# A change to a kernel

A Trainium2 kernel in Tile. Each change is traced through the code before it is run; then its result is given, and at the end why.

## The inputs

From the reference program:

~~~python
D_MODEL = 2048
BATCH = 1
SEQ = 256
DEPTH = 1
GRID_W = 64
GM_GROUPS = 8
GM_HEAD = 128
GM_WIDTH = GM_GROUPS * GM_HEAD
CHUNK = 128
NA_HEADS = 16
NA_HEAD_DIM = 64
NA_WIDTH = NA_HEADS * NA_HEAD_DIM
NA_KR = 8
NA_KC = 16
N_BRANCH = 2
IN_COLS = 2 * GM_WIDTH + 3 * NA_WIDTH + N_BRANCH * D_MODEL
D_FF = 5504
CONV_W = 3
RMS_EPS = 1e-6
LN_EPS = 1e-5
NEG_INF = -1e30
kernel_name = "hybrid_gmlp_natten_convffn_encoder"
_drawn_inputs = setup_inputs
def setup_inputs(seed: int = 0) -> dict:
    key = jax.random.key(seed)
    ks = jax.random.split(key, 17)
    f32 = jnp.float32
    n = lambda k, s: jax.random.normal(k, s, f32)
    return {
        "x": n(ks[0], (BATCH, SEQ, D_MODEL)),
        "norm_mix": 1.0 + 0.1 * n(ks[1], (DEPTH, D_MODEL)),
        "w_in": n(ks[2], (DEPTH, D_MODEL, IN_COLS)) * D_MODEL ** -0.5,
        "gm_ln_g": 1.0 + 0.1 * n(ks[3], (DEPTH, GM_WIDTH)),
        "gm_ln_b": 0.01 * n(ks[4], (DEPTH, GM_WIDTH)),
        "gm_w_s": n(ks[5], (DEPTH, GM_GROUPS, CHUNK, CHUNK)) * CHUNK ** -0.5,
        "gm_b_s": 1.0 + 0.1 * n(ks[6], (DEPTH, GM_GROUPS, CHUNK)),
        "na_rpb": 0.5 * n(ks[7], (DEPTH, NA_HEADS, 2 * NA_KR - 1, 2 * NA_KC - 1)),
        "w_branch": n(ks[8], (DEPTH, GM_WIDTH + NA_WIDTH, D_MODEL)) * GM_WIDTH ** -0.5,
        "w_out": n(ks[9], (DEPTH, D_MODEL, D_MODEL)) * D_MODEL ** -0.5,
        "norm_ffn": 1.0 + 0.1 * n(ks[10], (DEPTH, D_MODEL)),
        "w_up": n(ks[11], (DEPTH, D_MODEL, 2 * D_FF)) * D_MODEL ** -0.5,
        "conv_k": n(ks[12], (DEPTH, CONV_W, 2 * D_FF)) * CONV_W ** -0.5,
        "conv_b": 0.01 * n(ks[13], (DEPTH, 2 * D_FF)),
        "w_down": n(ks[14], (DEPTH, D_FF, D_MODEL)) * D_FF ** -0.5,
        "norm_final": 1.0 + 0.1 * n(ks[15], (D_MODEL,)),
    }
def setup_inputs(seed=0):
    import zlib
    import numpy as np
    out = dict(_drawn_inputs(seed))
    spreads = {}
    factors = {'gm_ln_b': 8.0, 'conv_b': 8.0}
    for name, (base, spread) in spreads.items():
        noise = np.random.default_rng([zlib.crc32(name.encode()), seed]).standard_normal(out[name].shape)
        drawn = base * np.exp(spread * noise) if base else spread * noise
        out[name] = __import__('jax').numpy.asarray(drawn.astype(out[name].dtype))
    for name, factor in factors.items():
        out[name] = (out[name] * factor).astype(out[name].dtype)
    return out
~~~

## The kernel

This version passes the check below. Parts that the changes do not touch are left out, as marked.

~~~python
from contextlib import ExitStack
import concourse.bass as bass
import concourse.tile as tile
from concourse import mybir
from concourse._compat import with_exitstack
from concourse.masks import make_identity
F32 = mybir.dt.float32
F32R = mybir.dt.float32r
AF = mybir.ActivationFunctionType
OP = mybir.AluOpType
AX = mybir.AxisListType
PSUM = bass.MemoryType.PSUM
T = 256
D = 2048
NT = T // 128
KD = D // 128
GMW = 1024
GMG = 8
HEADS = 16
NAW = 1024
DFF = 5504
NF = DFF // 128
IN_COLS = 2 * GMW + 3 * NAW + 2 * D
U0, V0, Q0, K0, VA0, GA0, GB0 = 0, 1024, 2048, 3072, 4096, 5120, 7168
RPB_R, RPB_C = 15, 31
NEG = -1e30
ROWS = T // 64
NBLK = 4
WIN = 32
WIN0 = (0, 8, 24, 32)
UNION = 40
HPG = 4
RUN = (ROWS - 1) * RPB_C + WIN
RMS_EPS = 1e-6
LN_EPS = 1e-5
LOAD_AHEAD = 7
SPLIT_AHEAD = 3
WAKE = (9, 8)
V_QUADS, V_ORDER = ((5, 6), (0, 1, 6, 7, 8, 9, 10, 11, 12, 13, 2, 3, 4, 5, 14, 15))
VA_QUADS, VA_ORDER = ((2, 4, 6), (6, 7, 0, 1, 2, 3, 10, 11, 4, 5, 14, 15, 12, 13, 8, 9))
X_TURN = ((0, 0), (3, 1), (1, 2), (4, 2), (5, 3), (2, 4), (6, 6), (7, 9))
SPLIT_TO = (3, 4, 4, 7, 8, 8, 11, 12, 12)
STATS_AT, NORM_AT, LN_AT, WS_AT, LATE_AT, ATTN_AT = (7, 15, 31, 31, 33, 2)
LOAD_WS, LOAD_LN, LOAD_LATE = (13, (21, 16, 17), 14)
GELU_AT = (21, 18)
X_SUMS = ((1, 3, 4), (2, 6, 9), (6, 18, 19))
GATE_PAIRS = (2, 4, 6)
GATE_QUADS = ((2, 4, 6), (1, 3, 5))
GATE_ORDER = (tuple(range(16)), (0, 1, 4, 5, 2, 3, 8, 9, 6, 7, 12, 13, 10, 11, 14, 15))
OUT_PAIRS = (3, 5)
OUT_QUADS = ((3, 5), (1, 3))
# ... lines 52 to 58 stand in the diff
    nc = tc.nc
    ctx.enter_context(tc.manual_schedule())
    def pool(name, side="left", bufs=1, space=None):
        kw = {} if space is None else {"space": space}
        st = ExitStack()
        p = st.enter_context(tc.tile_pool(name=name, bufs=bufs, side=side, reuse_waits="tile", **kw))
        return p, st
    def keep(name, side="left", bufs=1, space=None):
        p, st = pool(name, side, bufs, space)
        ctx.push(st)
        return p
    psum = keep("psum", bufs=8, space=PSUM)
    const = keep("const")
    wpool = keep("weights")
    tmp = keep("tmp")
    hpool = keep("hT")
    ypool, y_st = pool("yT", "right")
    junk = tmp.tile([128, 512], F32, name="junk")
    def bank():
        return psum.tile([128, 512], F32, name="bank")
    pieces = []
    def plan(src, row0, nk, blocks):
        first = len(pieces)
        for k in range(0, nk, 2):
            pieces.append((src, row0 + k * 128, min(2, nk - k), blocks, 128 * src.shape[-1]))
        return first
    def plan_wide(src, row0, order, c0):
        first = len(pieces)
        for k in order:
            pieces.append((src, row0 + k * 128, 2, (c0, 512, 1, 0), 512))
        return first
    raw, split_t = {}, {}
    whole, units = {}, {}
# ... lines 92 to 94 left out
    def load_to(n):
        while n_loaded[0] < min(n, len(pieces)):
# ... lines 97 to 101 left out
            src, r0, kn, (c0, cn, nb, cs), step = pieces[i]
            w = wpool.tile([128, 2, 512], F32, name="wraw", bufs=LOAD_AHEAD)
            ld = src.shape[-1]
            if i == 0:
                for k in range(kn):
                    nc.sync.dma_start(w[:, k, :cn], src[r0:r0 + 128, c0 + k * step:c0 + k * step + cn])
            elif nb == 1:
                nc.sync.dma_start(
                    w[:, :kn, :cn],
                    bass.AP(tensor=src.tensor, offset=src.offset + r0 * ld + c0,
                            ap=[[ld, 128], [step, kn], [1, cn]]))
            else:
                for b in range(nb):
                    nc.sync.dma_start(
                        w[:, :kn, b * cn:(b + 1) * cn],
                        bass.AP(tensor=src.tensor, offset=src.offset + r0 * ld + c0 + b * cs,
# ... lines 118 to 121 left out
    def split_to(n):
        while n_split[0] < min(n, len(pieces)):
            i = n_split[0]
            n_split[0] += 1
            src, r0, kn, (c0, cn, nb, cs), step = pieces[i]
            w = raw.pop(i)
# ... lines 128 to 146 left out
    def at(i, f):
        tasks.setdefault(i, []).append(f)
    cur = [0]
    def run_tasks(i):
        while tasks.get(i):
            tasks[i].pop(0)()
    def begin(i):
        cur[0] = i
# ... lines 155 to 164 left out
    def natural(src, row0, nk, c0, cn, acts, done):
        n0 = plan(src, row0, nk, (c0, cn, 1, 0))
        return ("nat", n0, nk, cn, acts, done)
    def stationary(src, row0, nk, c0, cn, nb, cs, acts, done):
        n0 = plan(src, row0, nk, (c0, cn, nb, cs))
        return ("ws", n0, nk, cn * nb, acts, done)
    def spread_products(g, ps, i, h, l):
        kind, n0, nk, m, acts, done = g
        k0 = 2 * (i - n0)
        def high(k):
            for b, p in enumerate(ps):
                nc.tensor.matmul(p, h[:, k - k0, b * 128:(b + 1) * 128], acts(k), start=k == 0, stop=k == nk - 1)
        def low(k):
            for b, p in enumerate(ps):
                nc.tensor.matmul(p[:, :T], l[:, k - k0, b * 128:(b + 1) * 128], acts(k)[:, 0, :],
# ... lines 180 to 185 left out
        if len(lows) == 4 or last:
            while lows:
                lows.pop(0)()
        if last:
            high(nk - 1)
    def products(g, ps, i, b, h, l):
        kind, n0, nk, m, acts, done = g
        k0 = 2 * (i - n0)
        for kk in range(min(2, nk - k0)):
            k = k0 + kk
            a = acts(k)
            st, sp = k == 0, k == nk - 1
            p = ps[b][:, :m]
            xh = a[:, 0, b * 128:(b + 1) * 128]
            xl = a[:, 1, b * 128:(b + 1) * 128]
            nc.tensor.matmul(p, xh, h[:, kk, :m], start=st, stop=False)
            nc.tensor.matmul(p, xl, h[:, kk, :m], start=False, stop=False)
            nc.tensor.matmul(p, xh, l[:, kk, :m], start=False, stop=sp)
    lows = []
    def run_group(g, by_block=0):
        kind, n0, nk, m, acts, done = g
        nblk = NT if kind == "nat" else m // 128
        n1 = n0 + (nk + 1) // 2
        ps = None
        for i in range(n0, n1 - by_block):
            begin(i)
            h, l = split_t.pop(i)
            if ps is None:
                ps = [bank() for _ in range(nblk)]
            if kind == "ws":
                spread_products(g, ps, i, h, l)
                continue
            for b in range(nblk):
                products(g, ps, i, b, h, l)
        if not by_block:
            done(ps, n1)
            return
        for b in range(nblk):
            for i in range(n1 - by_block, n1):
                if b == 0:
# ... lines 226 to 232 stand in the diff
            i = n0 + 2 * q
# ... lines 234 to 248 stand in the diff
        at(j, lambda: act_sums_split(box, room, name))
    def triple(p, x, h, l, st, sp):
        xh, xl = x
# ... lines 252 to 290 stand in the diff
        P = C = None
        def x_of(k, t):
            a = acts(k)
            return a[:, 0, t * 128:(t + 1) * 128], a[:, 1, t * 128:(t + 1) * 128]
        def plain(i, t, c):
            h, l = split_t[i]
            triple(C[t][c], x_of(order[i - n0], t), h[:, c], l[:, c], i == n0, i == n1 - 1)
        for i in range(n0, n1 - tail):
            begin(i)
            q, r = divmod(i - n0, 2)
            if C is None:
                c = [bank() for _ in range(4)]
                C = [c[:2], c[2:]]
            if q not in quads:
                for t, c in ((0, 0), (0, 1), (1, 0), (1, 1)) if i > 1 else ((0, 0), (1, 0), (0, 1), (1, 1)):
                    plain(i, t, c)
                split_t.pop(i)
                continue
            st, sp = q == quads[0], q == quads[-1]
            k, k1 = order[2 * q:2 * q + 2]
            if r == 0:
                if st:
                    P = [bank() for _ in range(4)]
                (h0, l0), (h1, l1) = split_t[i], split_t[i + 1]
                triple(P[0], x_of(k, 0), h0[:, 0], l0[:, 0], st, sp)
                triple(C[0][0], x_of(k1, 0), h1[:, 0], l1[:, 0], False, False)
                triple(C[0][1], boxes[q]["acts"]["s"][3], h1[:, 1], l1[:, 1], False, False)
                split_t.pop(i)
# ... lines 319 to 327 stand in the diff
        if not tail:
            done[1](C, n1)
            return
        for t in range(NT):
            for c in range(2):
                for i in range(n1 - tail, n1):
                    if t == 0 and c == 0:
                        begin(i)
                    plain(i, t, c)
                done[1](C, t, c)
    def finish_tasks():
        i = cur[0] + 1
        while any(tasks.values()):
            run_tasks(i)
            i += 1
    ident = const.tile([128, 128], F32)
    make_identity(nc, ident)
    xin, xin_st = pool("xin")
    xs = xin.tile([128, NT, D], F32)
    def load_x(c0, n):
        nc.sync.dma_start(xs[:, :, c0:c0 + n],
                          bass.AP(tensor=x.tensor, offset=x.offset + c0, ap=[[D, 128], [128 * D, NT], [1, n]]))
    def rows(src, off, n):
        return bass.AP(tensor=src.tensor, offset=src.offset + off, ap=[[128, n], [1, 128]])
    def vec_T(name, src, off, n, dst, queue=None):
        t = xin.tile([n, 128], F32, name=name)
        def load():
            (queue or nc.sync).dma_start(t, rows(src, off, n))
        def go():
            p = bank()
            nc.tensor.transpose(p[:, :n], t, ident[:n, :n])
            nc.vector.tensor_copy(dst, p[:, :n])
        return load, go
    gmix = const.tile([128, KD], F32)
    gffn = const.tile([128, KD], F32)
    ck = const.tile([128, 4, 2 * NF], F32)
# ... lines 364 to 366 left out
    def load_ws():
        nc.sync.dma_start(ws_raw, bass.AP(tensor=w_s.tensor, offset=w_s.offset,
# ... lines 369 to 379 left out
    late = [vec_T("gf_rows", norm_ffn, 0, KD, gffn)]
    for j in range(3):
        late.append(vec_T(f"ck_rows{j}", conv_k, j * 2 * DFF, 2 * NF, ck[:, j, :]))
    late.append(vec_T("cb_rows", conv_b, 0, 2 * NF, ck[:, 3, :]))
# ... lines 384 to 404 left out
    def split_pair(p, dsts, gs):
        for kk in range(2):
            nc.scalar.activation(dsts[kk][:, 0, :], p[:, kk * T:(kk + 1) * T], AF.Copy,
                                 scale=1.0 if gs is None else gs[:, kk:kk + 1])
        for kk in range(2):
            hi, lo, v = dsts[kk][:, 0, :].bitcast(F32), dsts[kk][:, 1, :], p[:, kk * T:(kk + 1) * T]
            if gs is None:
                nc.vector.tensor_sub(lo, v, hi)
            else:
                nc.vector.scalar_tensor_tensor(lo, v, gs[:, kk:kk + 1], hi, op0=OP.mult, op1=OP.subtract)
    def split_plain(p, dst):
        nc.scalar.activation(dst[:, 0, :], p, AF.Copy)
        nc.vector.tensor_sub(dst[:, 1, :], p, dst[:, 0, :].bitcast(F32))
    def new_pair(p, name):
        t = p.tile([128, 2, 2, T], F32R, name=name)
        pair_of[p, name] = t
        return [t[:, kk] for kk in range(2)]
    xT, pair_of = [], {}
    for c in range(KD // 2):
        xT += new_pair(hpool, f"h{c}")
    x_pairs = [pair_of[hpool, f"h{c}"] for c in range(KD // 2)]
    def x_chunk(c):
        p = bank()
        for kk in range(2):
            k = c * 2 + kk
            for t in range(NT):
                nc.tensor.transpose(p[:, kk * T + t * 128:kk * T + (t + 1) * 128],
                                    xs[:, t, k * 128:(k + 1) * 128], ident)
        split_pair(p, xT[2 * c:2 * c + 2], gmix[:, 2 * c:2 * c + 2])
    yT = []
    first_rooms = ("t13", "t24", "h13", "h24", "l13", "l24", "s0", "s1", "s2")
    def first_room(name, dt):
        return ypool.tile([128, 2, 512], dt, name=f"y{first_rooms.index('t13' if name == 'f' else name)}")
    def open_y():
        for k in range(KD // 2):
            yT.extend(new_pair(ypool, f"y{k}"))
        ypool.tile([128, Y_GAP // 4], F32, name="gap")
    groups = []
    st1 = {}
    gm_pool = {}
    def post_sums(P, x, spare):
# ... lines 446 to 459 stand in the diff
            gm_pool["v4"] = [[v[t][:, c * 512:(c + 1) * 512] for c in range(2)] for t in range(NT)]
            post_sums(P, gm_pool["v4"], junk)
        at(i + 1, go)
    def ev_v(ps, i):
        add_sums(ps, gm_pool["v4"])
        su = gm_pool["sum"] = const.tile([128, NT], F32, name="vsum")
        def gelu(t):
            v = gm_pool["v"][t]
            nc.scalar.activation(v, v, AF.Gelu_apprx_tanh, scale=st1["r"][:, t:t + 1], accum_out=su[:, t:t + 1])
        for t in range(NT):
            at(GELU_AT[t], lambda t=t: gelu(t))
        at(LN_AT, ln_stats)
    def ln_stats():
        i = cur[0]
        nm = const.tile([128, NT], F32, name="nmu")
        s2 = const.tile([128, NT], F32, name="vs2")
        s4 = const.tile([128, NT, 2], F32, name="vs4")
        nr = const.tile([128, NT], F32, name="nmr")
        su = gm_pool["sum"]
        nc.vector.tensor_scalar(nm, su, -1.0 / GMW, None, op0=OP.mult)
        box = {}
        def squares(t):
            for c in range(2):
                nc.scalar.activation(junk, gm_pool["v"][t][:, c * 512:(c + 1) * 512], AF.Square,
                                     bias=nm[:, t:t + 1], accum_out=s4[:, t, c:c + 1])
        def scale():
            nc.vector.tensor_add(s2, s4[:, :, 0], s4[:, :, 1])
            box["r"] = rstd("ln", s2, GMW, LN_EPS)
            nc.vector.tensor_mul(nr, nm, box["r"])
        def normal(t):
            v = gm_pool["v"][t]
            nc.scalar.activation(v, v, AF.Identity, scale=box["r"][:, t:t + 1], bias=nr[:, t:t + 1])
# ... lines 492 to 501 left out
    def ev_u(j):
        def done(ps, i):
# ... lines 504 to 506 left out
            us = combine(ps)
# ... lines 508 to 515 left out
        return done
    def combine(ps):
        outs = []
        bs = []
        for p in ps:
# ... lines 521 to 526 left out
    def mix(g):
# ... lines 528 to 535 left out
        split_plain(y, yT[g])
    at_pool = {}
    def ev_va_sums(P, i):
        def go():
            va = at_pool["va"] = [first_room(n, F32) for n in ("t13", "t24")]
            at_pool["va4"] = [[v[:, c] for c in range(2)] for v in va]
            post_sums(P, at_pool["va4"], junk)
        at(i + 1, go)
    def ev_va(ps, i):
        add_sums(ps, at_pool["va4"])
# ... lines 546 to 549 left out
        def windows(r):
            for b in range(NBLK):
                c0 = (r % 2) * 64 + WIN0[b]
                nc.gpsimd.dma_start(at_pool["v"][r * WIN:(r + 1) * WIN, b, :],
                                    va[r // 2][c0:c0 + WIN].rearrange("p a b -> p (a b)"))
# ... lines 555 to 562 left out
    def ev_qk(j):
        def done(ps, i):
            a = combine(ps)
            rows_of = (slice(0, 64), slice(64, 128))
            def spread(b):
# ... lines 568 to 573 left out
                for s in range(2):
                    own, oth = rows_of[s], rows_of[1 - s]
                    qs = A.tile([128, T], F32R, name=f"qs{s}")
                    ks = A.tile([128, T], F32R, name=f"ks{s}")
                    nc.scalar.activation(packed(qs[own]), in_blocks(q[own]), AF.Copy)
                    nc.scalar.activation(ks[own], k[own], AF.Copy)
                    nc.scalar.activation(ks[oth], k[own], AF.Copy)
                    nc.vector.tensor_sub(packed(qs[oth]), in_blocks(q[own]), packed(qs[own]).bitcast(F32))
                    nc.vector.tensor_sub(KL[s][own], k[own], ks[own].bitcast(F32))
# ... lines 583 to 588 left out
        return done
    def bias_start(i, g):
        A = at_pool["p"]
        runs = []
        def load(b, r):
# ... lines 594 to 596 left out
            nc.gpsimd.dma_start(
                runs[t][half * 64 + r:half * 64 + 64:ROWS, :, :RUN],
                bass.AP(tensor=rpb.tensor,
                        offset=rpb.offset + (g * HPG * RPB_R + ROWS + r) * RPB_C + WIN0[b] - 16 * b,
                        ap=[[1, 16], [RPB_R * RPB_C, HPG], [1, RUN]]))
        def keep_window(b):
            t, half = divmod(b, 2)
            own = slice(half * 64, (half + 1) * 64)
            bias = at_pool["bias", g][own, t]
            low = {0: 7, NBLK - 1: 23}.get(b, 15)
            high = {0: 22, NBLK - 1: 38}.get(b, 30)
# ... lines 608 to 610 left out
            def select(dst, src, n, side):
                sign, base, k0, k1 = side
                nc.gpsimd.affine_select(out=dst[:, :, k0:k1], in_=src[:, :, k0:k1] if src is dst else src,
                                        pattern=[[0, n], [4 * sign, k1 - k0]], compare_op=OP.is_ge, fill=NEG,
                                        base=base + 4 * sign * k0, channel_multiplier=sign)
            for h in range(HPG):
                run = runs[t][own, h]
                select(bias[:, h].rearrange("p (i k) -> p i k", k=WIN),
                       bass.AP(tensor=run.tensor, offset=run.offset, ap=[run.ap[0], [RPB_C, ROWS], [1, WIN]]),
# ... lines 620 to 631 left out
    def attend(hp, i):
        A = at_pool["p"]
        box = {}
        def scores():
            Q, K, KL = at_pool.pop(("qk", hp))
            pp = [bank() for _ in range(2)]
            for s in range(2):
                for t in range(NT):
                    o = pp[s][:, t * ROWS * UNION:(t + 1) * ROWS * UNION].rearrange("p (r c) -> p r c", r=ROWS)
                    c, k0 = slice(t * 128, (t + 1) * 128), WIN0[2 * t]
                    for n, k in enumerate((K[s], KL[s])):
# ... lines 643 to 646 left out
            for s in range(2):
                for half in range(2):
                    own = slice(half * 64, (half + 1) * 64)
                    v = pp[s][own, :NT * ROWS * UNION].rearrange("p (t r c) -> p t r c", t=NT, c=UNION)
                    nc.vector.scalar_tensor_tensor(
                        sc[own, s].rearrange("p t (r c) -> p t r c", c=WIN), v[:, :, :, half * 8:half * 8 + WIN], 0.125,
                        bias[own, :, (2 * hp + s) % HPG].rearrange("p t (r c) -> p t r c", c=WIN),
# ... lines 654 to 657 left out
            box.update(p=sc, mx=mx, sm=sm)
            if hp % 2 and hp < HEADS // 2 - 1:
                bias_start(cur[0] + 1, hp // 2 + 1)
        def soft():
            sc, mx, sm = box["p"], box["mx"], box["sm"]
# ... lines 663 to 667 left out
        def weigh():
            sc, sm = box["p"], box["sm"]
# ... lines 670 to 672 left out
        def turn():
            sc = box["p"]
# ... lines 675 to 681 left out
            box["pT"] = pT
        def apply():
            pT = box["pT"]
# ... lines 685 to 691 left out
            at_pool["done"] = at_pool.get("done", 0) + 1
# ... lines 693 to 698 left out
        at(i + 5, turn)
# ... lines 700 to 703 left out
    def ev_gate(br, j):
        def done(ps, i):
# ... lines 706 to 708 left out
            for t in range(NT):
                nc.scalar.activation(g[:, t, :], ps[t], AF.Sigmoid, scale=st1["r"][:, t:t + 1])
        return done
    def ev_gate_sums(br):
        def done(P, i):
            def go():
                gate_tile(br)
                mg["x", br] = [[mg["t", br][:, t, c * 512:(c + 1) * 512] for c in range(2)] for t in range(NT)]
                post_sums(P, mg["x", br], junk)
            at(i + 1, go)
        return done
    def ev_gate_wide(br):
        def done(ps, i):
            g = mg["t", br]
            add_sums(ps, mg["x", br])
# ... lines 724 to 729 left out
        return done
    def ev_branch(br, j):
        def done(ps, i):
            g = mg[br, j]
            for t in range(NT):
                nc.vector.tensor_mul(g[:, t, :], ps[t], g[:, t, :])
            if br == 1:
                for t in range(NT):
                    nc.vector.tensor_add(g[:, t, :], g[:, t, :], mg[0, j][:, t, :])
                at(i + 2, lambda: turn_m(j))
        return done
    def open_m(half):
        p, mg["m_st", half] = pool(f"mT{half}")
        for c in range(half * 4, half * 4 + 4):
            mg["mT"] += new_pair(p, f"m{c}")
            mg["pairs"].append(pair_of[p, f"m{c}"])
    mg["mT"], mg["pairs"] = [], []
    def turn_m(j):
        if j == 2:
            open_m(1)
        g = mg[1, j]
        for k2 in range(2):
            p = bank()
            for kk in range(2):
                c = k2 * 2 + kk
                for t in range(NT):
                    nc.tensor.transpose(p[:, kk * T + t * 128:kk * T + (t + 1) * 128],
                                        g[:, t, c * 128:(c + 1) * 128], ident)
            k = j * 4 + k2 * 2
            split_pair(p, mg["mT"][k:k + 2], None)
    rs = {}
    def ev_sums(j, room):
        def done(P, i):
            x2 = rs["x2"]
            p1, p5, p6, p7 = P
            x11, x12, x21, x22 = (x2[:, t, c * 512:(c + 1) * 512] for t in range(2) for c in (j, j + 1))
            m = {}
            def first_half():
                ab, cd = room("t13", F32), room("t24", F32)
# ... lines 769 to 782 stand in the diff
    def load_residual(j):
        nc.gpsimd.dma_start(rs["x2"][:, :, j * 512:(j + 1) * 512],
                            bass.AP(tensor=x.tensor, offset=x.offset + j * 512,
                                    ap=[[D, 128], [128 * D, NT], [1, 512]]))
    def ev_out(g):
        def done(ps, i):
            x2 = rs["x2"]
            for t in range(NT):
                for c in range(2):
                    v = x2[:, t, (2 * g + c) * 512:(2 * g + c + 1) * 512]
                    nc.vector.tensor_add(v, ps[t][c], v)
            def squares(j):
                for t in range(NT):
                    nc.scalar.activation(junk, x2[:, t, j * 512:(j + 1) * 512], AF.Square,
                                         accum_out=rs["ss"][:, t, j:j + 1])
            for c in range(2):
                at(i + TURN_X2[g] + c, lambda j=2 * g + c: turn_x2(j))
                at(i + 3 + c, lambda j=2 * g + c: squares(j))
            if g == 1:
                at(i + 5, norm2)
        return done
    def norm2():
        s = const.tile([128, NT], F32, name="ss2")
        nc.vector.tensor_reduce(s, rs["ss"], axis=AX.X, op=OP.add)
        r = rstd("n2", s, D, RMS_EPS)
        at(cur[0] + 3, lambda: rs.__setitem__("rb", bcast_cols(r)))
    def turn_x2(j):
        x2 = rs["x2"]
        for k2 in range(2):
            p = bank()
            for kk in range(2):
                c = j * 4 + k2 * 2 + kk
                for t in range(NT):
                    nc.tensor.transpose(p[:, kk * T + t * 128:kk * T + (t + 1) * 128],
                                        x2[:, t, c * 128:(c + 1) * 128], ident)
            k = j * 4 + k2 * 2
            rs["h", k], rs["h", k + 1] = new_pair(hpool, f"h{k // 2}")
            split_pair(p, (rs["h", k], rs["h", k + 1]), gffn[:, k:k + 2])
    ff = {}
    def ev_up(f0, nb):
# ... lines 823 to 828 stand in the diff
                u = tmp.tile([128, T], F32, name="ta", bufs=6)
                nc.vector.tensor_add(u, p[:, :T], t)
                a.append(u)
            def conv(b):
                c = []
                for u, ch in ((a[b], f0 + b), (a[n + b], NF + f0 + b)):
                    nc.vector.tensor_mul(u, u, rs["rb"])
                    v = ff["p"].tile([128, T], F32, name="tc", bufs=4)
                    nc.scalar.activation(v, u, AF.Identity, scale=ck[:, 1, ch:ch + 1], bias=ck[:, 3, ch:ch + 1])
                    c.append((u, v, ch))
                for u, v, ch in c:
                    nc.vector.scalar_tensor_tensor(v[:, 1:], u[:, :T - 1], ck[:, 0, ch:ch + 1], v[:, 1:],
                                                   op0=OP.mult, op1=OP.add)
                    nc.vector.scalar_tensor_tensor(v[:, :T - 1], u[:, 1:], ck[:, 2, ch:ch + 1], v[:, :T - 1],
                                                   op0=OP.mult, op1=OP.add)
                at(cur[0] + 1, lambda: gate(b, c[0][1], c[1][1]))
            def gate(b, g, v):
# ... lines 846 to 851 stand in the diff
        return done
    fin = {}
    def add_down(p, t, j):
        x2 = rs["x2"]
        c = slice(j * 512, (j + 1) * 512)
        nc.vector.tensor_add(x2[:, t, c], p, x2[:, t, c])
    def square_columns(t, j):
        nc.scalar.activation(junk, rs["x2"][:, t, j * 512:(j + 1) * 512], AF.Square,
                             accum_out=fin["ss"][:, t, j:j + 1])
    def scale_columns(t, j):
        c = rs["x2"][:, t, j * 512:(j + 1) * 512]
        nc.vector.tensor_mul(c, c, fin["g", j])
    def ev_down(ps, i):
        for j in range(2):
            for t in range(NT):
                add_down(ps[t][j], t, j)
        def squares(j):
            for t in range(NT):
                square_columns(t, j)
        def columns(j):
            for t in range(NT):
                scale_columns(t, j)
            fin["load"]()
        for j in range(2):
            at(i + 2 + j, lambda j=j: squares(j))
            at(i + 4 + j, lambda j=j: columns(j))
    def finish_start():
        fin["part"] = const.tile([128, NT], F32, name="part")
        nc.vector.tensor_reduce(fin["part"], fin["ss"][:, :, 0:2], axis=AX.X, op=OP.add)
        nc.vector.tensor_scalar(fin["part"], fin["part"], 1.0 / D, RMS_EPS, op0=OP.mult, op1=OP.add)
    def finish(ps, t, c):
        x2 = rs["x2"]
        add_down(ps[t][c], t, 2 + c)
# ... lines 885 to 913 left out
                (nc.scalar if n == 3 else nc.sync).dma_start(out[0, t * 128:(t + 1) * 128, cuts[n]:cuts[n + 1]],
                                                             x2[:, t, cuts[n]:cuts[n + 1]])
        if t:
            write()
        else:
            fin["out"] = write
    w_in2 = w_in[0]
    w_br, w_o, w_u, w_d = w_branch[0], w_out[0], w_up[0], w_down[0]
    xt = lambda k: xT[k]
    s_room = {}
    def sums_room(name, dt):
        return s_room["p"].tile([128, 2, 512], dt, name=name)
    def odd_room(name, dt):
        return s_room["odd"].tile([128, 2, 512], dt, name=name)
    first_sums = {2 * q: {} for q, _, _ in X_SUMS}
    g_v = wide(w_in2, 0, V_ORDER, V0, xt, V_QUADS, first_room, (ev_v_sums, ev_v), first_sums,
               odd_room)
    g_va = wide(w_in2, 0, VA_ORDER, VA0, xt, VA_QUADS, first_room, (ev_va_sums, ev_va), first_sums)
    for n, (q, i, j) in enumerate(X_SUMS):
        sum_acts_at(i, j, first_sums[2 * q], lambda q=q: x_pairs[q],
                    lambda name, dt, i=i: first_room("s2" if name == "f" and i < 9 else name, dt), f"s{n}")
    g_u = [stationary(w_in2, 0, KD, U0 + j * 512, 512, 1, 0, xt, ev_u(j)) for j in range(2)]
    def g_qk(j):
        return stationary(w_in2, 0, KD, Q0 + j * 256, 256, 2, K0 - Q0, xt, ev_qk(j))
    def g_gate(br, j):
        return natural(w_in2, 0, KD, (GA0, GB0)[br] + j * 512, 512, xt, ev_gate(br, j))
    def g_branch(br, j):
        return natural(w_br, br * 1024, 8, j * 512, 512, lambda k: yT[br * 8 + k], ev_branch(br, j))
    g_at = [g_qk(0), g_gate(0, 0), g_qk(1), g_gate(1, 0), g_qk(2), g_gate(0, 1), g_qk(3), g_gate(1, 1),
            g_branch(0, 0), g_branch(0, 1)]
    g_m = [g_branch(1, 0), g_branch(1, 1)]
    x_sums, m_sums = ({2 * q: {} for q in qs} for qs in (GATE_PAIRS, OUT_PAIRS))
    g_gw = [wide(w_in2, 0, GATE_ORDER[br], (GA0, GB0)[br] + 1024, xt, GATE_QUADS[br], sums_room,
# ... lines 947 to 953 stand in the diff
    for n, q in enumerate(OUT_PAIRS):
        i = g_o[0][1] + 3 + 3 * n
        sum_acts_at(i, i + 1, m_sums[2 * q], lambda q=q: mg["pairs"][q], sums_room, f"s{n}")
    g_up = []
# ... lines 958 to 968 stand in the diff
    at(0, lambda: x_chunk(0))
    at(0, lambda: first["rest"]())
    at(0, lambda: keep_awake(WAKE[1]))
    for c, i in X_TURN[1:]:
        at(i, lambda c=c: x_chunk(c))
    xsq = const.tile([128, NT, 4], F32)
    def x_stats(c, t):
        nc.scalar.activation(junk, xs[:, t, c * 512:(c + 1) * 512], AF.Square, accum_out=xsq[:, t, c:c + 1])
    def x_norm():
        s = const.tile([128, NT], F32, name="ss1")
        nc.vector.tensor_reduce(s, xsq, axis=AX.X, op=OP.add)
        r = rstd("n1", s, D, RMS_EPS)
        st1["r"] = r
    for n in range(8):
        at(STATS_AT + n, lambda n=n: x_stats(*divmod(n, 2)))
    at(NORM_AT, x_norm)
    at(LATE_AT, lambda: st1.__setitem__("rb", bcast_cols(st1["r"])))
    G, G_st = pool("gmlp", "right")
    gm_pool["p"] = G
    gm_pool["wsT"] = G.tile([128, GMG, 128], F32, name="wsT")
    gm_pool["g"] = G.tile([128, GMW], F32, name="lng")
    gm_pool["b"] = G.tile([128, GMW], F32, name="lnb")
    gm_pool["bs"] = G.tile([128, GMG, 128], F32, name="bsb")
    preload[LOAD_WS] = [load_ws]
    for n, (dst, src) in enumerate(((gm_pool["g"], ln_g), (gm_pool["b"], ln_b),
                                    (gm_pool["bs"].rearrange("p a b -> p (a b)"), b_s))):
        preload[LOAD_LN[n]] = [lambda dst=dst, src=src: nc.sync.dma_start(
            dst, bass.AP(tensor=src.tensor, offset=src.offset, ap=[[0, 128], [1, GMW]]))]
    def turn_ws(h):
        p = bank()
        for g in range(4):
            nc.tensor.transpose(p[:, g * 128:(g + 1) * 128], ws_raw[:, h * 4 + g, :], ident)
# ... lines 1001 to 1003 left out
    preload[LOAD_LATE] = [ld for ld, _ in late]
    for n, (_, f) in enumerate(late):
        at(LATE_AT + n // 2, f)
    def open_attn():
        xin_st.close()
        A, at_pool["st"] = pool("attn")
# ... lines 1010 to 1016 left out
    s_room["odd"], odd_st = pool("odd")
# ... lines 1018 to 1023 left out
    G_st.close()
    mg["p"], mg_st = pool("merge", "right")
    for g in g_at[1:]:
        run_group(g)
    run_group(g_m[0])
    assert at_pool["done"] == HEADS // 2
    at_pool["st"].close()
    open_m(0)
    s_room["p"], s_st = pool("sums")
    for g in g_m[1:]:
        run_group(g)
    for g in g_gw:
        run_wide(g)
    s_st.close()
    for g in g_m2:
        run_group(g)
    rs["ss"] = const.tile([128, NT, 4], F32, name="ss_2")
    def open_x2():
        mg_st.close()
        y_st.close()
        xp, xp_st = pool("x2", "right")
        ctx.push(xp_st)
        rs["x2"] = xp.tile([128, NT, D], F32, name="x2")
        s_room["p"], s_room["st"] = pool("sums")
        for j in range(4):
            load_residual(j)
    at(g_o[0][1] + 2, open_x2)
    for g in g_o:
        run_wide(g)
    s_room["st"].close()
    for half in (1, 0):
        mg["m_st", half].close()
    fa, fa_st = pool("act")
# ... lines 1057 to 1062 stand in the diff
    at(g_up[0][1] + 3, open_conv)
    for g in g_up:
        run_group(g)
    def open_fin():
        fc["st"].close()
        fin["p"], fin_st = pool("fin", "right")
        ctx.push(fin_st)
        for _ in range(2):
            load_fin()
    fin["ss"] = const.tile([128, NT, 4], F32, name="ss_3")
    at(g_dn[0][1] + 6, open_fin)
    def load_fin():
        j = fin["next"] = fin.get("next", -1) + 1
        fin["g", j] = fin["p"].tile([128, 512], F32, name="gfin", bufs=2)
        nc.gpsimd.dma_start(fin["g", j], bass.AP(tensor=norm_final.tensor, offset=norm_final.offset + j * 512,
                                                 ap=[[0, 128], [1, 512]]))
    fin["load"] = load_fin
    at(g_dn[1][1] + 20, sqrt_ready)
    at(g_dn[1][1] + 24, finish_start)
    run_wide(g_dn[0])
    run_wide(g_dn[1], SPLIT_AHEAD + 1)
    finish_tasks()
_INS = ['x', 'norm_mix', 'w_in', 'gm_ln_g', 'gm_ln_b', 'gm_w_s', 'gm_b_s', 'na_rpb', 'w_branch', 'w_out',
        'norm_ffn', 'w_up', 'conv_k', 'conv_b', 'w_down', 'norm_final']
_OUTS = [((1, 256, 2048), 'float32')]
def kernel(**inputs):
    import numpy as _np
    import concourse.bacc as _bacc
    import concourse.tile as _tile
    from concourse import mybir as _mybir
    from concourse.bass_utils import run_bass_kernel_spmd as _run
    nc = _bacc.Bacc("TRN2", target_bir_lowering=False, num_devices=1, dynamic_dma_scratch_size=4096)
    arrays, args = {}, []
# ... lines 1096 to 1099 left out
    for i, (shape, dtype) in enumerate(_OUTS):
# ... lines 1101 to 1105 left out
    got = tuple(r.results[0][f"out_{i}_dram"] for i in range(len(_OUTS)))
    return got[0]
~~~

## The check

Each version is built for the chip and then run in the instruction-level simulator with its race detector on. The run must end, and the outputs must be finite and agree with the reference within bounds. A version can fail by a data race, a semaphore race, a deadlock, NaN or inf, wrong values, a read of memory that it has not written, or a refusal by the build. The simulator fills memory that was never written with NaN and refuses most reads of bytes that still belong to an earlier tile. Tile gives a tile its slot at its first write; tiles of one tag take their slots in the order in which the code first writes them, while other ready work may be reordered; a deadlock over slots is found when the kernel is built. The race detector takes semaphore waits and drains, with what follows from them, as order. Queue order serves between TensorE's matmuls and transposes, except in the row-tile case below; on another engine it does not order a compute instruction's write after an earlier compute instruction's read, whatever the distance. It also counts as data races, when nothing orders them, two engines on one PSUM bank and 32-partition quadrant, reads included; two matmuls from different row tiles of one tiling mode into one bank and quadrant; and two Pool instructions in which different Q7 cores both read or both write the same 16 partitions, the cores being counted from each operand's start partition. A wait on an engine's compute instruction covers its earlier compute instructions. Most reads of SBUF or PSUM bytes last written under another tensor's name are refused, padding included.

## Change 1, to the kernel above

~~~diff
--- before.py
+++ after.py
@@ -52,7 +52,8 @@
 OUT_ORDER = (tuple(range(16)), (0, 1, 6, 7, 2, 3, 10, 11, 4, 5, 8, 9, 12, 13, 14, 15))
 TURN_X2 = (13, 1)
 Y_GAP = 224
-DOWN_QUADS = ((2, 4, 6, 8, 10, 12, 14, 16, 18), (3, 5, 7, 9, 11, 13, 15, 17))
+DOWN_PAIRS = (3, 5, 7, 9, 11, 12, 14, 16, 17, 19, 20)
+DOWN_QUADS = (DOWN_PAIRS, (1, 3, 5, 7, 8, 10, 12, 13, 15, 17, 18))
 @with_exitstack
 def trunk_kernel(ctx, tc, x, norm_mix, w_in, ln_g, ln_b, w_s, b_s, rpb, w_branch, w_out,
                  norm_ffn, w_up, conv_k, conv_b, w_down, norm_final, out):
@@ -226,7 +227,7 @@
                     begin(i)
                 products(g, ps, i, b, *split_t[i])
             done(ps, b)
-    def wide(src, row0, order, c0, acts, quads, room, done, sums=None, odd=None, lead=5):
+    def wide(src, row0, order, c0, acts, quads, room, done, sums=None, odd=None, stored=None):
         n0 = plan_wide(src, row0, order, c0)
         boxes = {}
         for n, q in enumerate(quads):
@@ -234,15 +235,16 @@
             own = odd if odd and n % 2 else room
             whole[i] = whole[i + 1] = None
             units[i], units[i + 1] = 1, 2
+            late = q - 1 in quads
             b = boxes[q] = {}
-            if sums is None:
+            if stored:
                 b["acts"] = {}
-                sum_acts_at(i - 5, i - 4, b["acts"], lambda k=order[2 * q]: ff["ap"][k // 2], room, "s")
+                at(i - 4, lambda b=b, k=order[2 * q]: stored(k // 2, b["acts"]))
             else:
                 b["acts"] = sums[order[2 * q]]
-            at(i - lead, lambda i=i, b=b: weight_sums(i, b, room))
-            at(i - 2, lambda b=b, own=own: weight_sums_split(b, own, 0))
-            at(i - 1, lambda b=b, own=own: weight_sums_split(b, own, 1))
+            at(i - 1 if late else i - 3, lambda i=i, b=b: weight_sums(i, b, room))
+            for h in range(2):
+                at(i - 1 + h if late else i - 2, lambda b=b, own=own, h=h: weight_sums_split(b, own, h))
         return ("wide", n0, order, acts, quads, boxes, done)
     def sum_acts_at(i, j, box, pair, room, name):
         at(i, lambda: act_sums(pair(), box, room))
@@ -252,39 +254,40 @@
         nc.tensor.matmul(p, xh, h, start=st, stop=False)
         nc.tensor.matmul(p, xl, h, start=False, stop=False)
         nc.tensor.matmul(p, xh, l, start=False, stop=sp)
+    def act_blocks(w, a11, a21, a12, a22):
+        s3, n1, p2, s4 = (w[:, n * 128:(n + 1) * 128] for n in range(4))
+        nc.vector.tensor_sub(s3, a11, a21)
+        nc.vector.tensor_sub(n1, a22, a21)
+        nc.vector.tensor_add(p2, n1, a11)
+        nc.vector.tensor_sub(s4, a12, p2)
     def act_sums(a, box, room):
         w = room("f", F32)
         f = w[:, 0].rearrange("p (k t) -> p k t", k=2)
         nc.vector.tensor_add(f, a[:, :, 0, :].bitcast(F32), a[:, :, 1, :].bitcast(F32))
-        s1, s2, s3, s4 = (w[:, 1, n * 128:(n + 1) * 128] for n in range(4))
-        nc.vector.tensor_add(s1, f[:, 0, 128:], f[:, 1, 128:])
-        nc.vector.tensor_sub(s3, f[:, 0, :128], f[:, 0, 128:])
-        nc.vector.tensor_sub(s2, s1, f[:, 0, :128])
-        nc.vector.tensor_sub(s4, f[:, 1, :128], s2)
+        act_blocks(w[:, 1], *(f[:, k, t * 128:(t + 1) * 128] for k in range(2) for t in range(2)))
         box["w"] = w
     def act_sums_split(box, room, name):
         w = box.pop("w")
         o = room(name, F32R)
         nc.scalar.activation(o[:, 0], w[:, 1], AF.Copy)
         nc.vector.tensor_sub(o[:, 1], w[:, 1], o[:, 0].bitcast(F32))
-        box["s"] = [(o[:, 0, n * 128:(n + 1) * 128], o[:, 1, n * 128:(n + 1) * 128]) for n in range(4)]
+        box["s"] = sums_of(o)
+    def sums_of(o):
+        return [(o[:, 0, n * 128:(n + 1) * 128], o[:, 1, n * 128:(n + 1) * 128]) for n in range(4)]
     def weight_sums(i, box, room):
         r0, r1 = whole.pop(i), whole.pop(i + 1)
         t13, t24 = room("t13", F32), room("t24", F32)
-        nc.gpsimd.tensor_sub(t13[:, 0], r0[:, 1], r0[:, 0])
-        nc.gpsimd.tensor_sub(t13[:, 1], r1[:, 1], r0[:, 1])
-        nc.gpsimd.tensor_sub(t24[:, 0], r1[:, 1], t13[:, 0])
-        nc.gpsimd.tensor_sub(t24[:, 1], r1[:, 0], t24[:, 0])
+        nc.vector.tensor_add(t13[:, 0], r0[:, 0], r0[:, 1])
+        nc.vector.tensor_add(t24[:, 1], t13[:, 0], r1[:, 1])
+        nc.vector.tensor_add(t13[:, 1], r0[:, 1], r1[:, 1])
+        nc.vector.tensor_add(t24[:, 0], r1[:, 0], t24[:, 1])
         box["w"] = (t13, t24)
-        box["t"] = {}
     def weight_sums_split(box, room, n):
-        t = box["w"][n]
-        name = ("13", "24")[n]
+        t, name = box["w"][n], ("13", "24")[n]
         h, l = room("h" + name, F32R), room("l" + name, F32R)
         nc.scalar.activation(h, t, AF.Copy)
         nc.vector.tensor_sub(l, t, h.bitcast(F32))
-        box["t"][1 + n] = (h[:, 0], l[:, 0])
-        box["t"][3 + n] = (h[:, 1], l[:, 1])
+        box.setdefault("t", {}).update({m: (h[:, c], l[:, c]) for c, m in enumerate(((1, 3), (4, 2))[n])})
     def run_wide(g, tail=0):
         kind, n0, order, acts, quads, boxes, done = g
         n1 = n0 + len(order)
@@ -319,9 +322,9 @@
                 split_t.pop(i + 1)
                 continue
             S, W = boxes[q]["acts"]["s"], boxes[q]["t"]
-            triple(P[1], S[0], *W[1], st, sp)
-            triple(P[3], S[2], *W[3], st, sp)
-            triple(P[2], S[1], *W[2], st, sp)
+            triple(P[1], S[1], *W[1], st, sp)
+            triple(P[3], S[0], *W[3], st, sp)
+            triple(P[2], S[2], *W[2], st, sp)
             triple(C[1][0], x_of(k1, 1), *W[4], False, False)
             if sp:
                 done[0](P, i)
@@ -446,14 +449,14 @@
         p1, p5, p6, p7 = P
         (x11, x12), (x21, x22) = x
         nc.scalar.activation(x11, p1, AF.Copy)
-        nc.vector.tensor_add(spare, p6, x11)
+        nc.vector.tensor_sub(spare, x11, p6)
         nc.vector.tensor_add(x12, p5, spare)
         nc.vector.tensor_add(x21, p7, spare)
         nc.vector.tensor_add(x22, p5, x21)
     def add_sums(ps, x):
         for t in range(NT):
             for c in range(2):
-                nc.vector.tensor_add(x[t][c], ps[t][c], x[t][c])
+                (nc.vector.tensor_sub if c else nc.vector.tensor_add)(x[t][c], ps[t][c], x[t][c])
     def ev_v_sums(P, i):
         def go():
             v = gm_pool["v"] = [gm_pool["p"].tile([128, GMW], F32, name=f"vg{t}") for t in range(NT)]
@@ -769,14 +772,14 @@
                 m["v"], m["u3"], m["w"] = cd[:, 0], cd[:, 1], ab[:, 0]
                 nc.scalar.activation(ab[:, 0], p1, AF.Copy)
                 nc.vector.tensor_add(x11, p1, x11)
-                nc.vector.tensor_add(ab[:, 1], p6, ab[:, 0])
+                nc.vector.tensor_sub(ab[:, 1], ab[:, 0], p6)
                 nc.vector.tensor_add(m["v"], p5, ab[:, 1])
                 nc.vector.tensor_add(m["u3"], p7, ab[:, 1])
                 nc.vector.tensor_add(m["w"], p5, m["u3"])
             def second_half():
-                nc.vector.tensor_add(x12, x12, m["v"])
+                nc.vector.tensor_sub(x12, x12, m["v"])
                 nc.vector.tensor_add(x21, x21, m["u3"])
-                nc.vector.tensor_add(x22, x22, m["w"])
+                nc.vector.tensor_sub(x22, x22, m["w"])
             at(i + 1, first_half)
             at(i + 2, second_half)
         return done
@@ -823,6 +826,7 @@
         def done(ps, i):
             n = nb
             a = []
+            own = {}
             for p in ps:
                 t = tmp.tile([128, T], F32, name="tb", bufs=3)
                 nc.scalar.activation(t, p[:, T:], AF.Copy)
@@ -846,6 +850,17 @@
                 nc.scalar.activation(g, g, AF.Silu)
                 nc.vector.tensor_mul(g, g, v)
                 at(cur[0] + 1, lambda: split_plain(g, ff["a"][f0 + b]))
+                own[b] = g
+                if b and f0 // 2 in ff["kept"]:
+                    at(cur[0] + 2, sums)
+                    at(cur[0] + 3, sums_split)
+            def sums():
+                own["w"] = ff["more"].tile([128, 512], F32, name="sw")
+                act_blocks(own["w"], *(own[k][:, t * 128:(t + 1) * 128] for k in range(2) for t in range(2)))
+            def sums_split():
+                o = ff["more"].tile([128, 2, 512], F32R, name="so")
+                split_plain(own["w"], o)
+                nc.gpsimd.dma_start(ff["kept"][f0 // 2], o.bitcast(F32))
             at(i + 1, lambda: conv(0))
             if n > 1:
                 at(i + (5 if f0 + 3 == NF else 3), lambda: conv(1))
@@ -947,7 +962,7 @@
                  (ev_gate_sums(br), ev_gate_wide(br)), x_sums) for br in range(2)]
     g_m2 = [g_branch(br, j) for j in (2, 3) for br in range(2)]
     g_o = [wide(w_o, 0, OUT_ORDER[g], g * 1024, lambda k: mg["mT"][k], OUT_QUADS[g], sums_room,
-                (ev_sums(2 * g, sums_room), ev_out(g)), m_sums, lead=5 if g else 3) for g in range(2)]
+                (ev_sums(2 * g, sums_room), ev_out(g)), m_sums) for g in range(2)]
     for n, q in enumerate(GATE_PAIRS):
         i = g_gw[0][1] - 3 + 3 * n
         sum_acts_at(i, i + 1, x_sums[2 * q], lambda q=q: x_pairs[q], sums_room, f"s{n}")
@@ -958,11 +973,23 @@
     for f in range(0, NF, 2):
         nb = min(2, NF - f)
         g_up.append(stationary(w_u, 0, KD, f * 128, nb * 128, 2, DFF, lambda k: rs["h", k], ev_up(f, nb)))
-    h_room = {n: f"h{i}" for i, n in enumerate(("t13", "t24", "h13", "h24", "l13", "l24", "f", "s"))}
+    h_room = {n: f"h{i}" for i, n in enumerate(("t13", "t24", "h13", "h24", "l13", "l24", "s0", "s1"))}
     def down_room(name, dt):
         return hpool.tile([128, 2, 512], dt, name=h_room[name])
-    g_dn = [wide(w_d, 0, range(NF), g * 1024, lambda k: ff["a"][k], DOWN_QUADS[g], down_room,
-                 (ev_sums(2 * g, down_room), ev_down if g == 0 else finish)) for g in range(2)]
+    def stored(pair, box):
+        n = ff["turn"] = ff.get("turn", -1) + 1
+        o = down_room(f"s{n % 2}", F32R)
+        nc.gpsimd.dma_start(o.bitcast(F32), ff["kept"][pair])
+        box["s"] = sums_of(o)
+    def down_order(g):
+        free = [p for p in range(NF // 2) if p not in DOWN_PAIRS]
+        kept = list(DOWN_PAIRS)
+        pairs = [(kept if q in DOWN_QUADS[g] else free).pop(0) for q in range(NF // 2)]
+        return tuple(2 * p + kk for p in pairs for kk in range(2)) + (NF - 1,)
+    g_dn = [wide(w_d, 0, down_order(g), g * 1024, lambda k: ff["a"][k], DOWN_QUADS[g], down_room,
+                 (ev_sums(2 * g, down_room), ev_down if g == 0 else finish), stored=stored) for g in range(2)]
+    dram = keep("dram", space=bass.MemoryType.DRAM)
+    ff["kept"] = {p: dram.tile([128, 2, 512], F32, name=f"sums{p}") for p in DOWN_PAIRS}
     preload[0] = [lambda: load_x(0, 256)]
     for n, (c, _) in enumerate(X_TURN[1:]):
         preload[n + 2] = [lambda c=c: load_x(256 * c, 256)]
@@ -1057,6 +1084,8 @@
     ctx.push(fa_st)
     ff["ap"] = [fa.tile([128, min(2, NF - k), 2, T], F32R, name=f"a{k // 2}") for k in range(0, NF, 2)]
     ff["a"] = [ff["ap"][k // 2][:, k % 2] for k in range(NF)]
+    ff["more"], more_st = pool("more")
+    ctx.push(more_st)
     fc = {}
     def open_conv():
         ff["p"], fc["st"] = pool("conv", "right")
~~~

### Trace

1. Hunks in order.
 - Constants: `DOWN_PAIRS` and `DOWN_QUADS` have 11 entries per group. Group 0 now ends at q=20 and group 1 begins at q=1.
 - `wide`: `lead` goes and `stored` comes. `weight_sums` moves to i-3 (i-1 if late), the splits to i-2 (i-1 and i if late). Rooms t13, t24, h13, l13, h24, l24.
 - `act_blocks`, `act_sums`, `sums_of`, `weight_sums`, `weight_sums_split`: new block formulas, and Pool gives way to Vector for the weights.
 - `run_wide`: S indices permuted.
 - `post_sums`, `add_sums`, `ev_sums`: signs.
 - `ev_up`: sums made during the up phase and stored to DRAM through pool `more` (tags sw, so).
 - `g_o`: `lead` dropped. `h_room`: "f","s" become "s0","s1". `stored`, `down_order`, the `dram` tiles and pool `more` are added.

2. Are the formulas right? Activation blocks: w = (a11-a21, a22-a21, a11+a22-a21, a12-a11-a22+a21), so S[0..3] in that order. The arguments come k outer, t inner: a11, a21, a12, a22, which matches the signature. Weights: W1=b11+b12, W3=b12+b22, W2=b11+b12+b22, W4=b11+b12+b21+b22. The tuple `((1, 3), (4, 2))` gives t24[:,0] to 4 and t24[:,1] to 2, as they were computed.

3. Products: p1=a11b11, p5=(a22-a21)W1, p6=(a11+a22-a21)W2, p7=(a11-a21)W3. With spare=p1-p6, p5+spare = -a11b12-(a11+a22-a21)b22. C[0][1] holds S[3]·b22, and C[0][1] minus that value is a11b12+a12b22. p7+spare = a21b11-a22W2, and with a22W4 it becomes a21b11+a22b21. p5 plus that x21 is -a21b12-a22b22, which is subtracted. `(nc.vector.tensor_sub if c else nc.vector.tensor_add)(x[t][c], ps[t][c], x[t][c])` has the right sign for column 1. In `ev_sums`, x12 and x22 subtract v and w, x21 adds u3. The values are right.

4. Does `down_order` place the stored pairs at the quad positions? There are 11 kept pairs, 10 free pairs and 21 positions; both lists are exhausted exactly, and k=42 is appended. Group 0 is the identity order. `stored(k // 2, ...)` therefore looks up only keys in `DOWN_PAIRS`. Closed.

5. Are the DRAM sums written before they are read? For pair 20 (f0=40), `done` gets i = the group's n1, conv(1) runs at i+5, gate at i+6, `sums` at i+8 and `sums_split` at i+9. The f=42 group has 8 pieces, so i+8 is the down start, n0. The store is traced at n0+1. Pair 20 is read at n0+40-4, and the first read, pair 3, is at n0+2. The next `tc` tiles (bufs=4) are first written at i+9 by the f=42 group's conv(0), after `sums` at i+8, and `open_fin` closes that pool at n0+6. Closed.

6. Two slots s0/s1: a tile stored at i-4 replaces the one two quads earlier, last read at that quad's i+1. Smallest distance over two quads: 7 to 10, or 5 to 8, is 6 pieces; 6-4=2 > 1. Across the groups: q=19 is used until 39, group 1's q=1 (i=45) stores at 41. Closed.

7. Late quads: q=12 of group 0, i=24. Split 0 is traced at 23 and writes h13, whose previous holder (q=11, i=22) is read by TensorE at piece 23 for W[1] and W[3]. If tasks run in `begin`, those matmuls follow in the code. ScalarE then waits for TensorE, and those matmuls need only S and W made earlier, so no cycle shows. t13 is rewritten at 23, after q=11's splits at 20. Closed.

8. Does the slot mechanism accept a read traced after the next tile's first write? In the code before the change, V quad 5 (i=10) has sums at 5 and splits at 8 and 9, while V quad 6 (i=12) has sums at 7, both through `room("t13", F32)` in bufs=1. The second t13 was thus first written, in code order, before the first one's readers. It passed because the writer was Pool and the readers were ScalarE and VectorE: the Pool write simply waits for them. So a new tile waits for all accessors of the old one, even later-traced ones.

9. The junction of the two down groups, counted from group 0's n0=0. There are 43 pieces, so group 1 has n0=43. Group 0's last quad is q=20: r=1 at i=41, `sp` is true, and `done[0](P, i)` runs `ev_sums`, which queues `first_half` at 42 and `second_half` at 43. `first_half` takes `ab, cd = room("t13", F32), room("t24", F32)`, tags h0 and h1.

10. Group 1's first quad is q=1, i=43+2=45; q-1=0 is not a quad, so it is not late: `weight_sums` at 42, both splits at 43. It takes the same h0 and h1. In `tasks[42]` the `weight_sums` entry was appended when `wide` was called, and `first_half` only during piece 41; `tasks[i].pop(0)` runs `weight_sums` first.

11. So the order is: at 42, VectorE writes t13 A and t24 A; at 42, `nc.scalar.activation(ab[:, 0], p1, AF.Copy)` first-writes t13 B; at 43, `nc.scalar.activation(h, t, AF.Copy)` reads t13 A. B needs A's release, and A's release needs the ScalarE read of A, which stands behind B's write on ScalarE. The Trainium skill states that the ScalarE queue is strict FIFO. Does another engine break the cycle? No: `m["v"]` is written into cd, i.e. t24 B, by VectorE at 42, and t24 A is read by ScalarE and by VectorE's `tensor_sub(l, t, ...)` at 43, the same shape again.

12. Did the old constants avoid this? Old group 0 ended at q=18: `first_half` at 38. Old group 1 began at q=3, i=49, sums at 44. The windows were disjoint. For `g_o`: last quad q=5 gives `first_half` at 12; group 1's q=1 has i=18 and sums at 15. Disjoint as well. At the end of down group 1, `first_half` at its 38 follows the last splits of q=18 at 35 and 36. Only the junction at 42 fails.

13. Could reordering save it? If ready work moved ahead, ScalarE's split of A could go before `ab`. The kernel enters `tc.manual_schedule()`, which points to each engine keeping the written order; its rules are not printed. That is the remaining doubt.

14. Other places: `dma_start` between F32 views is legal on the Pool queue without a cast. Pool `more` adds 2 KiB + 4 KiB per partition, and the total cannot be formed from the printed lines.

15. Weighing: algebra, DRAM order and slots s0/s1 hold. The t13/t24 collision at piece 42 of the down phase puts a slot wait ahead of its own release on ScalarE and on VectorE. The forecast is a deadlock over slots, found at the build.

Verdict before the run: it deadlocks (chance of passing: 12 in 100).

### Result

The version deadlocked.

~~~text
DeadlockException: Deadlock detected!
Tile h0_12089 (needed by I-12091, InstActivation from kernel.py::773) is waiting for a slot of tag 'h0' (without tag= or offset=, a tile's tag is its name) of pool 'hT' (bufs=1); all of that tag's slots are held by h0_12083.
Tile gfin_12229 (needed by I-12230, InstDMACopy from kernel.py::1106) is waiting for a slot of tag 'gfin' (without tag= or offset=, a tile's tag is its name) of pool 'fin' (bufs=2); all of that tag's slots are held by gfin_11300, gfin_11302.
Tile bank_12130 (needed by I-12134, InstMatmult from kernel.py::254) is waiting for a slot of tag 'bank' (without tag= or offset=, a tile's tag is its name) of pool 'psum' (bufs=8); all of that tag's slots are held by bank_11148, bank_11149, bank_11150, bank_11151, bank_11304, bank_11305, bank_11306, bank_11307.
Tile wraw_12213 (needed by I-12214, InstDMACopy from kernel.py::110) is waiting for a slot of tag 'wraw' (without tag= or offset=, a tile's tag is its name) of pool 'weights' (bufs=7); all of that tag's slots are held by wraw_12038, wraw_12057, wraw_12077, wraw_12113, wraw_12146, wraw_12164, wraw_12187.
If the tiles on a line above must be live at the same time, raise bufs= for their tag or give some of them another tag.
  line 1132, in kernel: with _tile.TileContext(nc) as tc:
~~~

## Trying a fix

Steps 9 to 11 found it. `h0_12089` is the `ab` tile of `first_half` at piece 42, first written by I-12091 from line 773. The holder `h0_12083` is the `t13` of group 1's q=1, written at 42 and split only at 43. Its sums must follow `second_half`.

~~~diff
--- before.py
+++ after.py
@@ -236,5 +236,5 @@
             whole[i] = whole[i + 1] = None
             units[i], units[i + 1] = 1, 2
-            late = q - 1 in quads
+            late = q - 1 in quads or (stored and q == 1)
             b = boxes[q] = {}
             if stored:
~~~

Group 1's q=1 has i=45, so its sums move to 44 and its splits to 44 and 45, behind `second_half` at 43. Its blocks are first multiplied at 46, and q=3 rewrites `t13` at 46. Raw pieces are held as long as for the other late quads. Other groups keep their timing. The risk is what the deadlock hid: the DRAM round trip and the values, neither of which has been simulated yet. Chance of passing: 80 in 100.

The patched version passed the check.

The run confirms that moving the sums of q=1 to 44 frees both rooms and that nothing hidden stops the version; it was not run on a chip. The patch cures the fault, keeps all 11 quads per group and gives up two pieces of lead on this quad. "Its sums must follow `second_half`" is too strong: sums and splits that both come before `first_half` would also serve. No printed place needs the same mending.

## Why change 1 failed

The rule, from the code and the run: with one slot, no access of a tile may stand behind the next tile's first write, either on the same in-order engine or through other work that waits for that write. What protected these lines before the change was the gap at the junction: `first_half` and `second_half` of group 0 fell at 38 and 39, and the first sums of group 1 at 44.

On a chip. The build stops while the instructions are being ordered, so no program exists and nothing reaches a chip.

The trace in hindsight. Steps 9 to 11 decided it, and they hold. The failing run settles step 13's doubt: no reordering moved the split ahead of the activation. Step 7 rested on a left-out line ("If tasks run in `begin`"). The task order in step 10 follows from the printed `at` and `run_tasks`, and the numbers in the message agree with it. The `h1` collision of step 11 has the same timing, and the patched version removes it as well, since both rooms are rewritten only at 44, after `second_half` at 43.

To carry over. When quad positions or lead times move, recount, above all at the junction of two groups, which task first writes each one-slot room. Check that no reader of the earlier tile stands behind that write on the writing engine, or waits for it through another engine. A reader on another engine may come later in the code if it does not depend on that write.
